# A change to a kernel

A Trainium2 kernel in Tile. Each change is traced through the code before it is run; then its result is given, and at the end why.

## The inputs

From the reference program:

~~~python
D_MODEL = 1024
BATCH = 1
SEQ = 512
DEPTH = 2
CHUNK = 64
N_MIXERS = 2
N_ATTN_LAYERS = (DEPTH + 1) // 2
N_REC_LAYERS = DEPTH // 2
N_HEADS = 16
HEAD_DIM = D_MODEL // N_HEADS
LEFT_CHUNKS = 8
BAND_CHUNKS = LEFT_CHUNKS + 1
BAND = BAND_CHUNKS * CHUNK
MAX_REL_DIST = 128
N_REL = 2 * MAX_REL_DIST + 1
NEG_INF = -1e30
D_RNN = D_MODEL
N_RG_BLOCKS = 8
RG_BLOCK = D_RNN // N_RG_BLOCKS
CONV_WIDTH = 4
RG_C = 8.0
D_FF = 4 * D_MODEL
RMS_EPS = 1e-6
kernel_name = "hybrid_chunk_attn_rglru_trunk"
_drawn_inputs = setup_inputs
def setup_inputs(seed: int = 0) -> dict:
    key = jax.random.key(seed)
    ks = jax.random.split(key, 20)
    nrm = lambda k, shape, s: jax.random.normal(k, shape, jnp.float32) * s
    x = jax.random.normal(ks[0], (BATCH, SEQ, D_MODEL), jnp.float32)
    norm_mix = 1.0 + nrm(ks[1], (DEPTH, D_MODEL), 0.05)
    norm_mlp = 1.0 + nrm(ks[2], (DEPTH, D_MODEL), 0.05)
    attn_w_qkv = nrm(ks[3], (N_ATTN_LAYERS, D_MODEL, 3 * D_MODEL), D_MODEL ** -0.5)
    attn_w_o = nrm(ks[4], (N_ATTN_LAYERS, D_MODEL, D_MODEL), D_MODEL ** -0.5)
    attn_rel_bias = nrm(ks[5], (N_ATTN_LAYERS, N_HEADS, N_REL), 0.2)
    rec_w_in = nrm(ks[6], (N_REC_LAYERS, D_MODEL, 2 * D_RNN), D_MODEL ** -0.5)
    rec_b_in = nrm(ks[7], (N_REC_LAYERS, 2 * D_RNN), 0.02)
    rec_conv_w = nrm(ks[8], (N_REC_LAYERS, CONV_WIDTH, D_RNN), CONV_WIDTH ** -0.5)
    rec_conv_b = nrm(ks[9], (N_REC_LAYERS, D_RNN), 0.02)
    rec_w_ga = nrm(ks[10], (N_REC_LAYERS, N_RG_BLOCKS, RG_BLOCK, RG_BLOCK), RG_BLOCK ** -0.5)
    rec_b_ga = nrm(ks[11], (N_REC_LAYERS, N_RG_BLOCKS, RG_BLOCK), 0.02)
    rec_w_gx = nrm(ks[12], (N_REC_LAYERS, N_RG_BLOCKS, RG_BLOCK, RG_BLOCK), RG_BLOCK ** -0.5)
    rec_b_gx = nrm(ks[13], (N_REC_LAYERS, N_RG_BLOCKS, RG_BLOCK), 0.02)
    a0 = jax.random.uniform(ks[14], (N_REC_LAYERS, D_RNN), jnp.float32, 0.81, 0.998)
    s0 = a0 ** (1.0 / RG_C)
    rec_a_param = jnp.log(s0) - jnp.log1p(-s0)
    rec_w_o = nrm(ks[15], (N_REC_LAYERS, D_RNN, D_MODEL), D_RNN ** -0.5)
    rec_b_o = nrm(ks[16], (N_REC_LAYERS, D_MODEL), 0.02)
    mlp_w1 = nrm(ks[17], (DEPTH, D_MODEL, D_FF), D_MODEL ** -0.5)
    mlp_w2 = nrm(ks[18], (DEPTH, D_FF, D_MODEL), D_FF ** -0.5)
    norm_final = 1.0 + nrm(ks[19], (D_MODEL,), 0.05)
    return {"x": x, "norm_mix": norm_mix, "norm_mlp": norm_mlp,
            "attn_w_qkv": attn_w_qkv, "attn_w_o": attn_w_o, "attn_rel_bias": attn_rel_bias,
            "rec_w_in": rec_w_in, "rec_b_in": rec_b_in, "rec_conv_w": rec_conv_w,
            "rec_conv_b": rec_conv_b, "rec_w_ga": rec_w_ga, "rec_b_ga": rec_b_ga,
            "rec_w_gx": rec_w_gx, "rec_b_gx": rec_b_gx, "rec_a_param": rec_a_param,
            "rec_w_o": rec_w_o, "rec_b_o": rec_b_o,
            "mlp_w1": mlp_w1, "mlp_w2": mlp_w2, "norm_final": norm_final}
def setup_inputs(seed=0):
    import zlib
    import numpy as np
    out = dict(_drawn_inputs(seed))
    spreads = {}
    factors = {'rec_b_ga': 34.979, 'rec_b_gx': 8.0, 'rec_b_o': 4.962}
    for name, (base, spread) in spreads.items():
        noise = np.random.default_rng([zlib.crc32(name.encode()), seed]).standard_normal(out[name].shape)
        drawn = base * np.exp(spread * noise) if base else spread * noise
        out[name] = __import__('jax').numpy.asarray(drawn.astype(out[name].dtype))
    for name, factor in factors.items():
        out[name] = (out[name] * factor).astype(out[name].dtype)
    return out
~~~

## The kernel

This version passes the check below.

~~~python
from contextlib import ExitStack
import numpy as np
import concourse.bass as bass
import concourse.tile as tile
from concourse import mybir
from concourse._compat import with_exitstack
from concourse.masks import make_identity
F32 = mybir.dt.float32
F32R = mybir.dt.float32r
AF = mybir.ActivationFunctionType
ALU = mybir.AluOpType
P = 128
T = 512
D = 1024
KT = D // P
NH = 16
HD = 64
U = 256
EPS = 1e-6
NEG = -1e30
FILL = 7.6
WARM = 10
FIRST = ((0, 1), (1, 1), (2, 1), (3, 1), (4, 2), (6, 2))
C_MIX0, C_MLP0, C_MIX1, C_MLP1, C_FIN = 0, 8, 16, 24, 32
C_BIN, C_CW, C_CB, C_BGA, C_BGX, C_AP, C_BO = 40, 56, 88, 96, 104, 112, 120
def f(ap):
    return ap.bitcast(F32)
@with_exitstack
def trunk(ctx: ExitStack, tc: tile.TileContext, xT, cols, win, wqkv, wo, rwin, rga, rgx, rwo, w1, w2, out):
    nc = tc.nc
    V, S, G, PE = nc.vector, nc.scalar, nc.gpsimd, nc.tensor
    per = ctx.enter_context(tc.tile_pool(name="per", bufs=1))
    wraw = ctx.enter_context(tc.tile_pool(name="wraw", bufs=3))
    wsp = ctx.enter_context(tc.tile_pool(name="wsp", bufs=5))
    acts = ctx.enter_context(tc.tile_pool(name="acts", bufs=1))
    wk = ctx.enter_context(tc.tile_pool(name="wk", bufs=1))
    ps = ctx.enter_context(tc.tile_pool(name="ps", bufs=4, space=bass.MemoryType.PSUM))
    def mmp(name):
        return ps.tile([P, T], F32, name=name, tag="mm")
    def atp(name):
        return ps.tile([P, T], F32, name=name, tag="at")
    cst = per.tile([P, P], F32, name="cst")
    hT = []
    def residual(name):
        both = [per.tile([P, 4, T], F32, name=f"{name}{i}", tag=f"hx{i}") for i in range(2)]
        hT[:] = [both[k // 4][:, k % 4] for k in range(KT)]
    residual("x")
    hnH = [acts.tile([P, T], F32R, name=f"hnH{k}") for k in range(KT)]
    hnL = [acts.tile([P, T], F32R, name=f"hnL{k}") for k in range(KT)]
    ident = per.tile([P, P], F32, name="ident")
    ones = per.tile([P, P], F32, name="ones")
    onesR = per.tile([P, P], F32R, name="onesR")
    epsb = per.tile([P, 1], F32, name="epsb")
    spare = per.tile([P, 1], F32, name="spare")
    rt = per.tile([P, 4], F32, name="rt")
    sp4 = per.tile([P, KT], F32, name="sp4")
    sp8 = per.tile([P, KT], F32, name="sp8")
    nbin = per.tile([P, KT], F32, name="nbin")
    cbias = per.tile([P, KT], F32, name="cbias")
    nc.sync.dma_start(hT[0], xT[0:P, :])
    nc.scalar.dma_start(cst, cols)
    G.memset(epsb, EPS)
    G.memset(ones, 1.0)
    make_identity(nc, ident)
    V.tensor_copy(onesR, ones)
    def after(ins, first):
        tc.add_manual_dep(
            ins.ins, first.ins.name,
            mybir.DependencyInfo(mybir.DependencyClass.NoSync, mybir.DependencyReason.DATA), reason="order",
        )
    plan = []
    state = {"next": 0, "ready": [], "ahead": 4, "stop": None, "more": None, "units": 0}
    raws, start_ = {}, []
    def fetch():
        i = state["next"]
        state["next"] += 1
        kind, nk, srcs = plan[i]
        pool = wsp
        if state["more"] is not None:
            pool = state["more"] if state["units"] % 8 >= 5 else wsp
            state["units"] += 1
        H = pool.tile([P, 1024], F32R, name=f"wh{i}", tag="wh")
        L = pool.tile([P, 1024], F32R, name=f"wl{i}", tag="wl")
        n = 1024
        if kind == "plain":
            n = nk * sum(src.shape[1] for src in srcs)
            raw = wraw.tile([P, 1024], F32, name=f"wr{i}", tag="wr")
            rv = raw[:, :n].rearrange("p (k c) -> p k c", k=nk)
            c0 = 0
            for n_, src in enumerate(srcs):
                w = src.shape[1]
                queue = nc.scalar if i == 0 and n_ else nc.sync
                queue.dma_start(rv[:, :, c0 : c0 + w], src.rearrange("(k p) c -> p k c", p=P))
                c0 += w
        else:
            if kind == "11":
                for name, src in zip(("11", "21", "22", "12"), srcs):
                    raws[name] = state["raw"].tile([P, 1024], F32, name=f"b{name}_{i}", tag=f"b{name}")
                    nc.sync.dma_start(raws[name].rearrange("p (k c) -> p k c", k=4), src.rearrange("(k p) c -> p k c", p=P))
            for name, at_, with_ in (("s1", "21", "22"), ("s2", "22", "11"), ("s4", "12", "22")):
                if kind == name:
                    if kind == "s1":
                        V.tensor_add(raws["11"], raws["11"], raws["21"])
                    V.tensor_add(raws[at_], raws[at_], raws[with_])
            raw = raws[{"s1": "21", "s2": "22", "s3": "11", "s4": "12"}.get(kind, kind)]
        if i:
            S.copy(H[:, :n], raw[:, :n])
        else:
            start_.append(V.tensor_copy(H[:, :n], raw[:, :n]))
        low = V.tensor_sub(L[:, :n], raw[:, :n], f(H[:, :n]))
        if not i:
            start_.append(low)
        state["ready"].append((nk, H[:, :n].rearrange("p (k c) -> p k c", k=nk), L[:, :n].rearrange("p (k c) -> p k c", k=nk)))
    def prefetch(n):
        while len(state["ready"]) < n and state["next"] < len(plan) and state["next"] != state["stop"]:
            fetch()
    def want(n):
        prefetch(n + state["ahead"])
        got = [state["ready"].pop(0) for _ in range(n)]
        nk = got[0][0]
        return (lambda k, c: got[k // nk][1][:, k % nk, c]), (lambda k, c: got[k // nk][2][:, k % nk, c])
    def add(src, r0, c0, nk):
        for h in range(0, nk, 4):
            plan.append(("plain", 4, [src[r0 + h * P : r0 + (h + 4) * P, c0 : c0 + U]]))
    def add_qk(p):
        for part in range(2):
            plan.append(("plain", KT, [wqkv[:, part * D + p * P : part * D + (p + 1) * P]]))
    def add_v(g):
        for k0 in range(0, KT, 2):
            plan.append(("plain", 2, [wqkv[k0 * P : (k0 + 2) * P, 2 * D + g * T : 2 * D + (g + 1) * T]]))
    for k0, nk in FIRST:
        plan.append(("plain", nk, [wqkv[k0 * P : (k0 + nk) * P, part * D : part * D + U] for part in range(2)]))
    add_v(0), add_qk(2), add_qk(3), add_qk(4), add_v(1), add_qk(5), add_qk(6), add_qk(7)
    for r in (0, T):
        for u in range(4):
            add(wo, r, u * U, 4)
    starts = []
    def add_mlp(layer):
        starts.append(len(plan))
        for g in range(9):
            if g == 0:
                add(w1[layer], 0, 0, KT)
                add(w1[layer], 0, U, KT)
                continue
            if g < 8:
                rows, cs = (slice(0, T), slice(T, D)), (slice(g * T, g * T + U), slice(g * T + U, (g + 1) * T))
                srcs = [w1[layer][rows[k], cs[c]] for k, c in ((0, 0), (0, 1), (1, 1), (1, 0))]
                up_ = [(kind, 4, srcs) for kind in ("11", "s1", "12", "22", "s2", "s4", "s3")]
            else:
                up_ = []
            dn = [("plain", 4, [w2[layer][(g - 1) * T : g * T, u * U : (u + 1) * U]]) for u in range(4)]
            if up_:
                plan.extend(up_[0:2] + dn[0:1] + up_[2:3] + dn[1:2] + up_[3:5] + dn[2:3] + up_[5:7] + dn[3:4])
            else:
                plan.extend(dn)
    add_mlp(0)
    for u in range(8):
        add(rwin, 0, u * U, KT)
    for h in range(2):
        for u in range(2):
            add(rwo, h * T, u * U, 4)
    for u in range(2, 4):
        add(rwo, 0, u * U, KT)
    add_mlp(1)
    state["stop"] = starts[0] + 4
    def mm3(acc, WH, WL, XH, XL, start, stop):
        PE.matmul(acc, WH, XH, start=start, stop=False)
        PE.matmul(acc, WH, XL, start=False, stop=False)
        PE.matmul(acc, WL, XH, start=False, stop=stop)
    def project(accs, cols_, WH, WL, xs, mid=None):
        for k, (XH, XL) in enumerate(xs):
            if mid and k == len(xs) // 2:
                mid()
            for acc, c in zip(accs, cols_):
                mm3(acc, WH(k, c), WL(k, c), XH, XL, k == 0, k == len(xs) - 1)
    LO, HI = slice(0, U), slice(U, T)
    class Norm:
        def __init__(self, name, gain, c0=0, n=T, late=False, flat=False):
            self.name, self.gain, self.acc, self.last, self.c, self.n = name, gain, None, None, slice(c0, c0 + n), n
            self.late, self.flat = late, flat
        def split(self, k):
            g = cst[:, self.gain + k : self.gain + k + 1]
            S.activation(hnH[k], hT[k], AF.Copy, scale=g)
            return V.scalar_tensor_tensor(hnL[k], hT[k], g, f(hnH[k]), ALU.mult, ALU.subtract)
        def square(self, k, apart=False):
            if self.acc is None:
                self.acc = wk.tile([P, T], F32, name=f"{self.name}acc", tag="nacc")[:, : self.n]
                S.activation(self.acc, hT[k][:, self.c], AF.Square)
            else:
                sq = wk.tile([P, T], F32, name=f"{self.name}sq{k}", tag="nsq", bufs=2)[:, : self.n]
                if apart:
                    V.tensor_mul(sq, hT[k][:, self.c], hT[k][:, self.c])
                    self.last = sq
                    return
                S.activation(sq, hT[k][:, self.c], AF.Square)
                V.tensor_add(self.acc, self.acc, sq)
        def feed(self, k):
            if k == 0:
                tc.keep_in_program_order(S.activation(spare, epsb, AF.Sqrt))
            self.split(k)
            if not self.late:
                self.square(k)
        def sums(self):
            nt = self.n // P
            ss = atp(f"{self.name}ss")
            if self.flat:
                PE.matmul(ss, ones, self.acc, start=True, stop=True)
                self.r = wk.tile([P, T], F32, name=f"{self.name}r", tag="nr")
                S.activation(self.r, ss, AF.Sqrt, bias=epsb, scale=1.0 / D)
                V.reciprocal(self.r, self.r)
                return
            parts = [self.acc] if self.last is None else [self.acc, self.last]
            for n, part in enumerate(parts):
                for t in range(nt):
                    PE.matmul(
                        ss[:, 2 * t : 2 * t + 2], part[:, t * P : (t + 1) * P], ones[:, 0:2],
                        start=n == 0 and t == 0, stop=n == len(parts) - 1, skip_group_check=True,
                    )
            S.activation(rt[:, :nt], ss[:, 0 : 2 * nt : 2], AF.Sqrt, bias=epsb, scale=1.0 / D)
            V.reciprocal(rt[:, :nt], rt[:, :nt])
        def rstd(self):
            if self.flat:
                return self.r
            nt = self.n // P
            row = atp(f"{self.name}row")
            for t in range(nt):
                PE.matmul(row[:, t * P : (t + 1) * P], rt[:, t : t + 1].to_broadcast([P, P]), ident, start=True, stop=True)
            if self.last is not None:
                return row[:, : self.n]
            r = wk.tile([P, T], F32, name=f"{self.name}r", tag="nr")[:, : self.n]
            S.copy(r, row[:, : self.n])
            return r
    n0 = Norm("n0", C_MIX0)
    nm1 = Norm("nm1", C_MLP0, late=True, flat=True)
    with ExitStack() as actx:
        ab = actx.enter_context(tc.tile_pool(name="ab", bufs=1))
        a2 = actx.enter_context(tc.tile_pool(name="a2", bufs=2))
        ao = actx.enter_context(tc.tile_pool(name="ao", bufs=6))
        q, kk, vt, biases, oHL, oT = {}, {}, {}, {}, {}, {}
        HALF = (slice(0, HD), slice(HD, P))
        def bias_of(g):
            b = ab.tile([P, 4, T], F32, name=f"bias{g}", tag="bias")
            nc.sync.dma_start(b[:, :, 2 * P :], win[4 * g : 4 * g + 4].rearrange("h p j -> p h j"))
            for h in range(4):
                G.tensor_copy(b[:, h, 0 : 2 * P], b[:, h, 2 * P : 2 * P + 1].to_broadcast([P, 2 * P]))
            G.memset(b[0:HD, :, T - HD :], NEG)
            biases[g] = b
        def q_out(p, acc):
            tmp = a2.tile([P, T], F32, name=f"tq{p}", tag="tmp")
            V.scalar_tensor_tensor(tmp, acc, HD**-0.5, r0, ALU.mult, ALU.mult)
            for hh in range(2):
                own, oth = HALF[hh], HALF[1 - hh]
                t_ = ab.tile([P, T], F32R, name=f"q{p}{hh}", tag=f"q{hh}", bufs=2)
                S.copy(t_[own], tmp[own])
                V.tensor_sub(t_[oth], tmp[own], f(t_[own]))
                q[2 * p + hh] = t_
        def k_out(p, acc):
            tmp = a2.tile([P, T], F32, name=f"tk{p}", tag="tmp")
            V.tensor_mul(tmp, acc, r0)
            for hh in range(2):
                own, oth = HALF[hh], HALF[1 - hh]
                kh = ab.tile([P, T], F32R, name=f"kh{p}{hh}", tag=f"kh{hh}", bufs=2)
                kl = ab.tile([P, T], F32R, name=f"kl{p}{hh}", tag=f"kl{hh}", bufs=2)
                S.copy(kh[own], tmp[own])
                V.tensor_sub(kl[own], tmp[own], f(kh[own]))
                nc.sync.dma_start(f(kh[oth]), f(kh[own]))
                nc.sync.dma_start(f(kl[oth]), f(kl[own]))
                kk[2 * p + hh] = (kh, kl)
        def qk_steps(p, out_):
            WH, WL = want(1)
            acc = mmp(f"qk{p}{out_.__name__}")
            c = slice(0, P)
            for k in range(KT):
                mm3(acc, WH(k, c), WL(k, c), hnH[k], hnL[k], k == 0, k == KT - 1)
                yield 2
            out_(p, acc)
        def v_steps(g):
            WH, WL = want(4)
            for i in range(2):
                pool, tag = (per, f"hx{i}") if g == 0 else (ab, f"v{i}")
                vt[2 * g + i] = pool.tile([P, 4, 2, 4, HD], F32R, name=f"v{2 * g + i}", tag=tag)
            c = slice(0, T)
            for t in range(4):
                acc = (atp if g == 0 and t < 2 else mmp)(f"v{g}{t}")
                ts_ = slice(t * P, (t + 1) * P)
                for k in range(KT):
                    mm3(acc, hnH[k][:, ts_], hnL[k][:, ts_], WH(k, c), WL(k, c), k == 0, k == KT - 1)
                    yield 2
                for i in range(2):
                    av = acc[:, i * U : (i + 1) * U].rearrange("p (j h d) -> p j h d", j=2, h=2)
                    v = vt[2 * g + i]
                    for hh in range(2):
                        S.activation(v[:, t, :, 3 * hh, :], av[:, :, hh, :], AF.Copy, scale=rt[:, t : t + 1])
                        V.scalar_tensor_tensor(
                            v[:, t, :, 1 + hh, :], av[:, :, hh, :], rt[:, t : t + 1],
                            f(v[:, t, :, 3 * hh, :]), ALU.mult, ALU.subtract,
                        )
        def wo_steps(pairs, ncols, last):
            for u in range(D // ncols):
                WH, WL = want(1)
                for i in range(ncols // P):
                    m = u * (ncols // P) + i
                    acc = mmp(f"wo{pairs[0]}{m}")
                    c = slice(i * P, (i + 1) * P)
                    for n, p in enumerate(pairs):
                        mm3(acc, WH(n, c), WL(n, c), *oHL[p], n == 0, n == len(pairs) - 1)
                        yield 2
                    V.tensor_add(hT[m], acc, hT[m])
                    if last:
                        nm1.feed(m)
        seg = [0, P, 3 * P, 6 * P]
        pseg = [(0, 512), (512, 384), (1024, 256), (896, 128)]
        pts, pHL = {}, {}
        def score(h):
            kh, kl = kk[h]
            s0, s1, s2 = atp(f"s0{h}"), atp(f"s1{h}"), atp(f"s2{h}")
            sc = [s0[:, 0:P], s0[:, P : 3 * P], s1[:, : 3 * P], s2]
            pt = a2.tile([P, 10 * P], F32, name=f"p{h}", tag="p")
            mx = a2.tile([P, 4], F32, name=f"mx{h}", tag="mx")
            sm = a2.tile([P, 4], F32, name=f"sm{h}", tag="sm")
            b = biases[h // 4]
            for t in range(4):
                n = (t + 1) * P
                PE.matmul(sc[t], q[h][:, t * P : n], kl[:, :n], start=True, stop=False)
                PE.matmul(sc[t], q[h][:, t * P : n], kh[:, :n], start=False, stop=True)
            for t in range(4):
                n = (t + 1) * P
                V.tensor_tensor_reduce(
                    out=pt[:, seg[t] : seg[t] + n], in0=sc[t], in1=b[:, h % 4, T - n :],
                    scale=1.0, scalar=-3.0e38, op0=ALU.add, op1=ALU.max, accum_out=mx[:, t : t + 1],
                )
            V.tensor_scalar(mx, mx, -1.0, None, ALU.mult)
            for t in range(4):
                n = (t + 1) * P
                S.activation(
                    pt[:, seg[t] : seg[t] + n], pt[:, seg[t] : seg[t] + n], AF.Exp,
                    bias=mx[:, t : t + 1], accum_out=sm[:, t : t + 1],
                )
            V.reciprocal(sm, sm)
            for t in range(4):
                n = (t + 1) * P
                V.tensor_scalar(pt[:, seg[t] : seg[t] + n], pt[:, seg[t] : seg[t] + n], sm[:, t : t + 1], None, ALU.mult)
            pts[h] = pt
        def turn(h):
            pt = pts.pop(h)
            x0, x1, x2 = atp(f"x0{h}"), atp(f"x1{h}"), atp(f"x2{h}")
            dst = {(0, t): (x0, t * P) for t in range(4)}
            dst.update({(1, t): (x1, (t - 1) * P) for t in range(1, 4)})
            dst.update({(2, t): (x2, (t - 2) * P) for t in range(2, 4)})
            dst[3, 3] = (x1, 3 * P)
            for kt in (0, 1, 3, 2):
                for t in range(kt, 4):
                    b, c = dst[kt, t]
                    PE.transpose(b[:, c : c + P], pt[:, seg[t] + kt * P : seg[t] + (kt + 1) * P], ident)
            pH = a2.tile([P, 10 * P], F32R, name=f"pH{h}", tag="pH")
            pL = a2.tile([P, 10 * P], F32R, name=f"pL{h}", tag="pL")
            for b, c, n in ((x0, 0, T), (x1, T, T), (x2, 2 * T, 2 * P)):
                S.copy(pH[:, c : c + n], b[:, :n])
                V.tensor_sub(pL[:, c : c + n], b[:, :n], f(pH[:, c : c + n]))
            pHL[h] = (pH, pL)
        def weigh(h):
            pH, pL = pHL.pop(h)
            p, hh = h // 2, h % 2
            oa = mmp(f"oa{h}")
            for kt in range(4):
                c, n = pseg[kt]
                vv = vt[p // 2][:, kt, p % 2, 2 * hh : 2 * hh + 2, :].rearrange("p s d -> p (s d)")
                PE.matmul(oa[:, T - n :], vv, pL[:, c : c + n], start=kt == 0, stop=False)
                PE.matmul(oa[:, T - n :], vv, pH[:, c : c + n], start=False, stop=kt == 3)
            own, oth = HALF[hh], HALF[1 - hh]
            if hh == 0:
                oT[p] = a2.tile([P, T], F32, name=f"o{p}", tag="o", bufs=1)
            ax = a2.tile([P, T], F32, name=f"ax{h}", tag="ax", bufs=1)
            S.copy(ax[own], oa[oth])
            V.tensor_add(oT[p][own], oa[own], ax[own])
            if hh == 1:
                oH = ao.tile([P, T], F32R, name=f"oH{p}", tag="oH")
                oL = ao.tile([P, T], F32R, name=f"oL{p}", tag="oL")
                S.copy(oH, oT[p])
                V.tensor_sub(oL, oT[p], f(oH))
                oHL[p] = (oH, oL)
        warm = atp("warm")
        for i in range(WARM):
            PE.matmul(warm[:, :P], ones, ones, start=True, stop=True)
        accs = [mmp(f"qk0{i}") for i in range(4)]
        for k0, nk in FIRST:
            if k0 == 0:
                fetch()
                tc.keep_in_program_order(S.activation(spare, epsb, AF.Sqrt))
            for k in range(k0, k0 + nk):
                if k:
                    nc.sync.dma_start(hT[k], xT[k * P : (k + 1) * P, :])
                low = n0.split(k)
                if k < 2:
                    after(low, start_[k])
            if k0:
                fetch()
        for k in range(KT):
            n0.square(k)
        for k0, nk in FIRST:
            WH, WL = want(1)
            for k in range(k0, k0 + nk):
                if k == KT - 2:
                    n0.sums()
                if k == KT - 1:
                    r0 = n0.rstd()
                cs = [slice(i * P, (i + 1) * P) for i in range(4)]
                if k == 0:
                    for W, X in ((WH, hnH[0]), (WH, hnL[0]), (WL, hnH[0])):
                        for acc, c in zip(accs, cs):
                            PE.matmul(acc, W(0, c), X, start=W is WH and X is hnH[0], stop=False)
                    continue
                for acc, c in zip(accs, cs):
                    mm3(acc, WH(k - k0, c), WL(k - k0, c), hnH[k], hnL[k], False, k == KT - 1)
        bias_of(0)
        for i in range(2):
            q_out(i, accs[i])
            k_out(i, accs[2 + i])
        def qk(p):
            return [(f"q{p}", qk_steps(p, q_out), ("s", 2 * p - 3)), (f"k{p}", qk_steps(p, k_out), ("s", 2 * p - 3))]
        def vv_(g):
            return [(f"v{g}", v_steps(g), ("w", -1))]
        def wo_(name, pairs, ncols, last):
            return [(name, wo_steps(pairs, ncols, last), ("w", 2 * pairs[-1] + 1))]
        queue = vv_(0) + qk(2) + qk(3) + qk(4) + vv_(1) + qk(5) + qk(6) + qk(7)
        queue += wo_("woA", (0, 1, 2, 3), U, False) + wo_("woB", (4, 5, 6, 7), U, True)
        at = {"s": -1, "w": -1}
        credit = [0]
        def step():
            try:
                credit[0] -= next(queue[0][1])
            except StopIteration:
                queue.pop(0)
        def fill(n):
            credit[0] = min(credit[0], 3) + n
            while credit[0] > 0 and queue and at[queue[0][2][0]] >= queue[0][2][1]:
                step()
        def need(name):
            while any(name == item[0] for item in queue):
                step()
        for _ in range(2 * KT):
            step()
        for i in range(NH + 2):
            if i < NH:
                if i % 4 == 0 and i > 0:
                    bias_of(i // 4)
                if i >= 4:
                    need(f"k{i // 2}")
                score(i)
                at["s"] = i
            fill(FILL)
            if 0 <= i - 1 < NH:
                turn(i - 1)
            fill(FILL)
            if 0 <= i - 2 < NH:
                if i == 15:
                    need("woA")
                need(f"v{(i - 2) // 8}")
                weigh(i - 2)
                if i == 9:
                    residual("h")
                    for k in range(KT):
                        nc.sync.dma_start(hT[k], xT[k * P : (k + 1) * P, :])
                at["w"] = i - 2
            fill(FILL)
        need("woB")
    def constants(behind):
        ap = cst[:, C_AP : C_AP + KT]
        e, ng, zz, z2 = (per.tile([P, KT], F32, name=f"sp{i}") for i in range(4))
        after(V.tensor_scalar(ng, ap, -1.0, None, ALU.mult), behind)
        V.tensor_tensor(e, ap, ng, ALU.max)
        S.activation(e, e, AF.Exp, scale=-1.0)
        V.tensor_scalar(zz, e, 2.0, None, ALU.add)
        V.reciprocal(zz, zz)
        V.tensor_mul(zz, zz, e)
        V.tensor_mul(z2, zz, zz)
        V.tensor_scalar(sp4, z2, 1.0 / 17.0, 1.0 / 15.0, ALU.mult, ALU.add)
        for c in (13.0, 11.0, 9.0, 7.0, 5.0, 3.0, 1.0):
            V.tensor_mul(sp4, sp4, z2)
            V.tensor_scalar(sp4, sp4, 1.0 / c, None, ALU.add)
        V.tensor_mul(sp4, sp4, zz)
        V.tensor_scalar(ng, ng, 0.0, 4.0, ALU.max, ALU.mult)
        V.scalar_tensor_tensor(sp4, sp4, 8.0, ng, ALU.mult, ALU.add)
        V.tensor_scalar(sp8, sp4, -2.0, None, ALU.mult)
        after(V.tensor_scalar(nbin, cst[:, C_BIN : C_BIN + KT], -1.0, None, ALU.mult), behind)
        after(V.tensor_add(cbias, cst[:, C_CW : C_CW + KT], cst[:, C_CW + KT : C_CW + 2 * KT]), behind)
        for tap in (2, 3):
            V.tensor_add(cbias, cbias, cst[:, C_CW + tap * KT : C_CW + (tap + 1) * KT])
        V.tensor_mul(cbias, cbias, cst[:, C_BIN : C_BIN + KT])
        V.tensor_add(cbias, cbias, cst[:, C_CB : C_CB + KT])
    PAIR = (slice(0, P), slice(P, 2 * P))
    def mlp(ly, norm, nxt, halves):
        with ExitStack() as mctx:
            pool = lambda name, bufs: mctx.enter_context(tc.tile_pool(name=f"{name}{ly}", bufs=bufs))
            sr, wx, tp, cp, zp = pool("sr", 1), pool("wx", 3), pool("t", 1), pool("c", 1), pool("z", 2)
            state.update(raw=sr, more=wx, units=0, ahead=6, stop=starts[ly + 1] + 4 if ly + 1 < len(starts) else None)
            z, r, tH, tL = {}, [], [], []
            def sums_of(k):
                g, g2 = (cst[:, norm.gain + j : norm.gain + j + 1] for j in (k, k + 4))
                a = wk.tile([P, T], F32, name=f"ha{ly}{k}", tag="nsq", bufs=2)
                S.activation(a, hT[k], AF.Copy, scale=g)
                H = tp.tile([P, 4, U], F32R, name=f"tH{ly}{k}", tag=f"tH{k}")
                L = tp.tile([P, 4, U], F32R, name=f"tL{ly}{k}", tag=f"tL{k}")
                raw = zp.tile([P, 2, T], F32, name=f"ht{ly}{k}", tag=("zH0", "zH1", "zL0", "zL1")[k])
                raw = raw.rearrange("p i (j c) -> p (i j) c", j=2)
                V.tensor_sub(raw[:, 3], a[:, LO], a[:, HI])
                V.scalar_tensor_tensor(raw[:, 2], hT[k + 4][:, HI], g2, a[:, HI], ALU.mult, ALU.subtract)
                V.tensor_add(raw[:, 1], raw[:, 2], a[:, LO])
                V.scalar_tensor_tensor(raw[:, 0], hT[k + 4][:, LO], g2, raw[:, 1], ALU.mult, ALU.subtract)
                S.copy(H[:, 2:4], raw[:, 2:4])
                V.tensor_sub(L[:, 2:4], raw[:, 2:4], f(H[:, 2:4]))
                S.activation(H[:, 0:2], raw[:, 0:2], AF.Copy, scale=-1.0)
                V.scalar_tensor_tensor(L[:, 0:2], raw[:, 0:2], -1.0, f(H[:, 0:2]), ALU.mult, ALU.subtract)
                tH.append(H)
                tL.append(L)
            own = lambda k0, c: [(hnH[k0 + k][:, c], hnL[k0 + k][:, c]) for k in range(4)]
            sum_ = lambda n: [(tH[k][:, n], tL[k][:, n]) for k in range(4)]
            B11, B21, B22 = own(0, LO), own(4, LO), own(4, HI)
            def product(acc, xs):
                WH, WL = want(1)
                for j in range(2):
                    for k, (XH, XL) in enumerate(xs):
                        mm3(acc[:, j * U : (j + 1) * U], WH(k, PAIR[j]), WL(k, PAIR[j]), XH, XL, k == 0, k == 3)
            def pair(acc):
                return acc.rearrange("p (j c) -> p j c", j=2)
            def square(g, n, c):
                S.activation(c, c, AF.Square)
                zH = zp.tile([P, 2, T], F32R, name=f"zH{ly}{g}{n}", tag=f"zH{n}")
                zL = zp.tile([P, 2, T], F32R, name=f"zL{ly}{g}{n}", tag=f"zL{n}")
                S.copy(zH, c)
                V.tensor_sub(zL, c, f(zH))
                for i in range(2):
                    z[g, 2 * n + i] = (zH[:, i], zL[:, i])
            def relu2(g, n, c, op):
                ins = V.scalar_tensor_tensor(c, c, 0.0, r[0][:, None, :].to_broadcast([P, 2, T]), op, ALU.mult)
                square(g, n, c)
                if (ly, g, n) == (0, 3, 1):
                    constants(ins)
            def up(g):
                acc = {}
                def one(n, xs):
                    acc[n] = atp(f"p{n}{ly}{g}")
                    product(acc[n], xs)
                    acc[n] = pair(acc[n])
                cA = cp.tile([P, 2, T], F32, name=f"cA{ly}{g}", tag="cA")
                cB = cp.tile([P, 2, T], F32, name=f"cB{ly}{g}", tag="cB")
                w = pair(wk.tile([P, T], F32, name=f"w{ly}{g}", tag="nsq", bufs=2))
                one("1", B11)
                S.copy(w, acc["1"])
                yield
                one("5", t1)
                yield
                one("2", B21)
                V.tensor_add(cA[:, :, LO], acc["2"], w)
                yield
                one("4", t4)
                yield
                one("6", t2)
                V.tensor_add(w, acc["6"], w)
                V.tensor_add(cA[:, :, HI], acc["5"], w)
                yield
                one("3", B22)
                V.tensor_add(cA[:, :, HI], acc["3"], cA[:, :, HI])
                relu2(g, 0, cA, ALU.max)
                yield
                one("7", t3)
                V.tensor_add(w, acc["7"], w)
                V.tensor_add(cB[:, :, LO], acc["4"], w)
                V.tensor_add(cB[:, :, HI], acc["5"], w)
                relu2(g, 1, cB, ALU.min)
                yield
            held = {}
            def down(g, m):
                if m % 2 == 0:
                    held[0] = want(1)
                WH, WL = held[0]
                acc = mmp(f"d{ly}{g}{m}")
                project([acc], [PAIR[m % 2]], WH, WL, [z[g, k] for k in range(4)])
                V.tensor_add(hT[m], acc, hT[m])
                if g == 7:
                    nxt(m)
            xs = [(hnH[k], hnL[k]) for k in range(KT)]
            for k in range(KT):
                norm.square(k)
            for k in range(4):
                sums_of(k)
            cs = [cp.tile([P, 2, T], F32, name=f"c{n}{ly}0", tag=f"c{n}") for n in "AB"]
            for n in range(2):
                WH, WL = want(2)
                accs = [mmp(f"u{ly}{2 * n + i}") for i in range(2)]
                if n == 0:
                    project(accs, PAIR, WH, WL, xs)
                    norm.sums()
                    first = accs
                    continue
                for i in range(2):
                    project(accs[i : i + 1], PAIR[i : i + 1], WH, WL, xs)
                    if i == 0:
                        r.append(norm.rstd())
                        for j in range(2):
                            V.scalar_tensor_tensor(cs[0][:, j], first[j], 0.0, r[0], ALU.max, ALU.mult)
                        square(0, 0, cs[0])
                    V.scalar_tensor_tensor(cs[1][:, i], accs[i], 0.0, r[0], ALU.max, ALU.mult)
                square(0, 1, cs[1])
            t4, t2, t3, t1 = (sum_(n) for n in range(4))
            for g in range(1, 8):
                m = 0
                for n, _ in enumerate(up(g)):
                    for _ in range((0, 2, 1, 1, 1, 1, 2)[n]):
                        down(g - 1, m)
                        m += 1
            state.update(more=None, ahead=4)
            if not halves:
                for m in range(KT):
                    down(7, m)
                return
            ws = [want(1) for u in range(4)]
            tc.keep_in_program_order(S.activation(spare, epsb, AF.Sqrt))
            norms = [Norm(f"nf{h}", C_FIN, h * U, U) for h in range(2)]
            def finish(nf):
                nf.sums()
                rf = nf.rstd()
                for m in range(0, KT, 2):
                    o = sr.tile([P, 1024], F32, name=f"{nf.name}o{m}", tag=("b11", "b21", "b22", "b12")[m // 2])
                    o = o[:, :T].rearrange("p (i c) -> p i c", i=2)
                    for i in range(2):
                        g = cst[:, C_FIN + m + i : C_FIN + m + i + 1]
                        V.scalar_tensor_tensor(o[:, i], hT[m + i][:, nf.c], g, rf, ALU.mult, ALU.mult)
                        if nf.last is not None and m == 0:
                            (nc.sync, nc.scalar)[i].dma_start(out[i * P : (i + 1) * P, nf.c], o[:, i])
                    if nf.last is None or m:
                        nc.sync.dma_start(out[m * P : (m + 2) * P, nf.c].rearrange("(k p) c -> p k c", p=P), o)
            for h, nf in enumerate(norms):
                for m in range(KT):
                    acc = mmp(f"d{ly}7{m}{h}")[:, :U]
                    WH, WL = ws[m // 2]
                    project([acc], [PAIR[m % 2]], WH, WL, [(z[7, k][0][:, nf.c], z[7, k][1][:, nf.c]) for k in range(4)])
                    V.tensor_add(hT[m][:, nf.c], acc, hT[m][:, nf.c])
                    nf.square(m, h == 1 and m == KT - 1)
                    if h and m == 1:
                        finish(norms[0])
            finish(norms[1])
    n1 = Norm("n1", C_MIX1, flat=True)
    mlp(0, nm1, n1.feed, False)
    nm2 = Norm("nm2", C_MLP1, late=True, flat=True)
    with ExitStack() as rctx:
        rb = rctx.enter_context(tc.tile_pool(name="rb", bufs=1))
        r2 = rctx.enter_context(tc.tile_pool(name="r2", bufs=2))
        rd = rctx.enter_context(tc.tile_pool(name="rd", bufs=1))
        xs = [(hnH[k], hnL[k]) for k in range(KT)]
        rg, ix, gd = {}, {}, {}
        gates, rr, tabled = {}, [], []
        def table(ins):
            if tabled:
                tc.add_manual_dep(
                    ins.ins, tabled[-1].ins.name,
                    mybir.DependencyInfo(mybir.DependencyClass.NoSync, mybir.DependencyReason.DATA), reason="table",
                )
            tabled.append(ins)
        def gate_weights(u):
            graw = r2.tile([P, 2, 2, P], F32, name=f"graw{u}", tag="graw")
            gH = r2.tile([P, 2, 2, P], F32R, name=f"gH{u}", tag="gH")
            gL = r2.tile([P, 2, 2, P], F32R, name=f"gL{u}", tag="gL")
            for n, src in enumerate((rga, rgx)):
                nc.sync.dma_start(graw[:, n], src[2 * u : 2 * u + 2].rearrange("n c e -> c n e"))
            S.copy(gH, graw)
            V.tensor_sub(gL, graw, f(gH))
            gates[u] = (gH, gL)
        def conv(c, acc):
            xp = r2.tile([P, T + 4], F32, name=f"xp{c}", tag="xp")
            V.tensor_mul(xp[:, 3 : T + 3], acc, rr[0])
            V.tensor_copy(xp[:, 0:3], nbin[:, c : c + 1].to_broadcast([P, 3]))
            xc = r2.tile([P, T], F32, name=f"xc{c}", tag="xc", bufs=4)
            S.activation(xc, xp[:, 0:T], AF.Identity, bias=cbias[:, c : c + 1], scale=cst[:, C_CW + c : C_CW + c + 1])
            for tap in range(1, 4):
                w = cst[:, C_CW + 8 * tap + c : C_CW + 8 * tap + c + 1]
                V.scalar_tensor_tensor(xc, xp[:, tap : tap + T], w, xc, ALU.mult, ALU.add)
            xcH = r2.tile([P, T], F32R, name=f"xcH{c}", tag="xcH")
            xcL = r2.tile([P, T], F32R, name=f"xcL{c}", tag="xcL")
            S.copy(xcH, xc)
            V.tensor_sub(xcL, xc, f(xcH))
            return xc, xcH, xcL
        def gate(c, xc, xcH, xcL):
            gH, gL = gates[c // 2]
            ga, gx = atp(f"ga{c}"), atp(f"gx{c}")
            mm3(ga, gH[:, 0, c % 2], gL[:, 0, c % 2], xcH, xcL, True, True)
            mm3(gx, gH[:, 1, c % 2], gL[:, 1, c % 2], xcH, xcL, True, True)
            rg[c] = rb.tile([P, T], F32, name=f"rg{c}")
            ix[c] = rb.tile([P, T], F32, name=f"ix{c}")
            table(S.activation(rg[c], ga, AF.Sigmoid, bias=cst[:, C_BGA + c : C_BGA + c + 1]))
            table(S.activation(ix[c], gx, AF.Sigmoid, bias=cst[:, C_BGX + c : C_BGX + c + 1]))
            V.tensor_mul(ix[c], ix[c], xc)
        def decay(cs):
            for c in cs:
                ts[c] = r2.tile([P, T], F32, name=f"t{c}", tag="t", bufs=4)
                table(S.activation(ts[c], rg[c], AF.Tanh, scale=sp4[:, c : c + 1]))
                table(S.activation(rg[c], rg[c], AF.Exp, scale=sp8[:, c : c + 1]))
            for c in cs:
                ss[c] = r2.tile([P, T], F32, name=f"s{c}", tag="s", bufs=4)
                table(S.activation(ss[c], ts[c], AF.Sqrt))
        def scan(c):
            t, s_ = ts[c], ss[c]
            V.scalar_tensor_tensor(t, rg[c], 1.0, t, ALU.add, ALU.mult)
            V.tensor_scalar(t, t, -1.0, 1.0, ALU.mult, ALU.add)
            V.scalar_tensor_tensor(s_, rg[c], 1.0, s_, ALU.add, ALU.mult)
            V.tensor_mul(ix[c], s_, ix[c])
            V.tensor_tensor_scan(ix[c], t, ix[c], 0.0, ALU.mult, ALU.add)
        def y_out(c, acc):
            y = r2.tile([P, T + 4], F32, name=f"y{c}", tag="xp")[:, :T] if c % 2 else r2.tile([P, T], F32, name=f"y{c}", tag="xc", bufs=4)
            V.tensor_mul(y, acc, rr[0])
            table(S.activation(y, y, AF.Gelu_apprx_tanh, bias=cst[:, C_BIN + KT + c : C_BIN + KT + c + 1]))
            V.tensor_mul(y, y, ix[c])
            gH = rd.tile([P, T], F32R, name=f"gdH{c}")
            gL = rd.tile([P, T], F32R, name=f"gdL{c}")
            S.copy(gH, y)
            V.tensor_sub(gL, y, f(gH))
            gd[c] = (gH, gL)
        cv, ys, ts, ss = {}, {}, {}, {}
        gate_weights(0)
        for u in range(4):
            WH, WL = want(2)
            for i in range(2):
                c = 2 * u + i
                if i == 1 and u < 3:
                    gate_weights(u + 1)
                acc = mmp(f"xb{c}")
                project([acc], PAIR[i : i + 1], WH, WL, xs, (lambda: rr.append(n1.rstd())) if c == 1 else None)
                if c == 0:
                    n1.sums()
                    first = acc
                    continue
                if c == 1:
                    cv[0] = conv(0, first)
                if c >= 2:
                    gate(c - 2, *cv[c - 2])
                cv[c] = conv(c, acc)
                if c == 5:
                    decay(range(4))
        scan(0)
        for u in range(4):
            WH, WL = want(2)
            for i in range(2):
                c = 2 * u + i
                ys[c] = mmp(f"yb{c}")
                project([ys[c]], PAIR[i : i + 1], WH, WL, xs)
                if c < 2:
                    gate(c + 6, *cv[c + 6])
                    scan(c + 1)
                elif c == 2:
                    decay(range(4, KT))
                    scan(3)
                    for d in range(3):
                        y_out(d, ys[d])
                elif c == 3:
                    for d in range(4, KT):
                        scan(d)
                if c >= 3:
                    y_out(c, ys[c])
        accs = {m: (atp if m < 4 else mmp)(f"ro{m}") for m in range(KT)}
        def ro_out(m):
            V.scalar_tensor_tensor(hT[m], accs[m], cst[:, C_BO + m : C_BO + m + 1], hT[m], ALU.add, ALU.add)
            nm2.feed(m)
        for h in range(2):
            ws = [want(1) for u in range(2)]
            for k in range(4):
                for m in range(4):
                    (WH, WL), c = ws[m // 2], PAIR[m % 2]
                    mm3(accs[m], WH(k, c), WL(k, c), *gd[4 * h + k], h == 0 and k == 0, h == 1 and k == 3)
        for m in range(4):
            ro_out(m)
        for u in range(2, 4):
            WH, WL = want(2)
            for i in range(2):
                m = 2 * u + i
                project([accs[m]], PAIR[i : i + 1], WH, WL, [gd[k] for k in range(KT)])
                ro_out(m)
    mlp(1, nm2, None, True)
def kernel(**inputs):
    import concourse.bacc as _bacc
    from concourse.bass_utils import run_bass_kernel_spmd as _run
    a = {k: np.asarray(v) for k, v in inputs.items()}
    def col(v):
        return v.reshape(-1, P).T
    cols = np.concatenate(
        [col(a["norm_mix"][0]), col(a["norm_mlp"][0]), col(a["norm_mix"][1]), col(a["norm_mlp"][1]),
         col(a["norm_final"]), col(a["rec_b_in"][0]), col(a["rec_conv_w"][0]), col(a["rec_conv_b"][0]),
         col(a["rec_b_ga"][0]), col(a["rec_b_gx"][0]), col(a["rec_a_param"][0]), col(a["rec_b_o"][0])],
        axis=1,
    )
    rel = np.clip(P + np.arange(P)[:, None] - np.arange(2 * P)[None, :], -P, P) + P
    win = a["attn_rel_bias"][0][:, rel]
    arrs = {
        "xT": a["x"][0].T, "cols": cols, "win": win, "wqkv": a["attn_w_qkv"][0], "wo": a["attn_w_o"][0],
        "rwin": a["rec_w_in"][0], "rga": a["rec_w_ga"][0], "rgx": a["rec_w_gx"][0], "rwo": a["rec_w_o"][0],
        "w1": a["mlp_w1"], "w2": a["mlp_w2"],
    }
    nc = _bacc.Bacc("TRN2", target_bir_lowering=False, num_devices=1, dynamic_dma_scratch_size=1024)
    arrays, args = {}, []
    for name, v in arrs.items():
        v = np.ascontiguousarray(v)
        arrays[f"in_{name}"] = v
        args.append(nc.dram_tensor(f"in_{name}", v.shape, mybir.dt.from_np(v.dtype), kind="ExternalInput").ap())
    args.append(nc.dram_tensor("out_0", (D, T), F32, kind="ExternalOutput").ap())
    with tile.TileContext(nc) as tc:
        trunk(tc, *args)
    r = _run(nc, [arrays], core_ids=[0])
    return np.ascontiguousarray(r.results[0]["out_0"].T)[None]
~~~

## The check

Each version is built for the chip and then run in the instruction-level simulator with its race detector on. The run must end, and the outputs must be finite and agree with the reference within bounds. A version can fail by a data race, a semaphore race, a deadlock, NaN or inf, wrong values, a read of memory that it has not written, or a refusal by the build. The simulator fills memory that was never written with NaN and refuses most reads of bytes that still belong to an earlier tile. Tile gives a tile its slot at its first write; tiles of one tag take their slots in the order in which the code first writes them, while other ready work may be reordered; a deadlock over slots is found when the kernel is built. The race detector takes semaphore waits and drains, with what follows from them, as order. Queue order serves between TensorE's matmuls and transposes, except in the row-tile case below; on another engine it does not order a compute instruction's write after an earlier compute instruction's read, whatever the distance. It also counts as data races, when nothing orders them, two engines on one PSUM bank and 32-partition quadrant, reads included; two matmuls from different row tiles of one tiling mode into one bank and quadrant; and two Pool instructions in which different Q7 cores both read or both write the same 16 partitions, the cores being counted from each operand's start partition. A wait on an engine's compute instruction covers its earlier compute instructions. Most reads of SBUF or PSUM bytes last written under another tensor's name are refused, padding included.

## Change 1, to the kernel above

~~~diff
--- before.py
+++ after.py
@@ -200,12 +200,17 @@
             self.split(k)
             if not self.late:
                 self.square(k)
-        def sums(self):
+        def sums(self, room=lambda name: wk.tile([P, T], F32R, name=name, tag="nsq", bufs=2)):
             nt = self.n // P
             ss = atp(f"{self.name}ss")
             if self.flat:
-                PE.matmul(ss, ones, self.acc, start=True, stop=True)
-                self.r = wk.tile([P, T], F32, name=f"{self.name}r", tag="nr")
+                ss = ss[:, : self.n]
+                aH, aL = (room(f"{self.name}a{i}")[:, : self.n] for i in range(2))
+                S.copy(aH, self.acc)
+                V.tensor_sub(aL, self.acc, f(aH))
+                PE.matmul(ss, onesR, aH, start=True, stop=False)
+                PE.matmul(ss, onesR, aL, start=False, stop=True)
+                self.r = wk.tile([P, T], F32, name=f"{self.name}r", tag="nr")[:, : self.n]
                 S.activation(self.r, ss, AF.Sqrt, bias=epsb, scale=1.0 / D)
                 V.reciprocal(self.r, self.r)
                 return
@@ -616,9 +621,10 @@
                 return
             ws = [want(1) for u in range(4)]
             tc.keep_in_program_order(S.activation(spare, epsb, AF.Sqrt))
-            norms = [Norm(f"nf{h}", C_FIN, h * U, U) for h in range(2)]
+            norms = [Norm(f"nf{h}", C_FIN, h * U, U, flat=h == 0) for h in range(2)]
             def finish(nf):
-                nf.sums()
+                nf.sums(lambda name: cp.tile([P, 2, T], F32R, name=name, tag="cA" if name[-1] == "0" else "cB")[:, 0])
+                yield
                 rf = nf.rstd()
                 for m in range(0, KT, 2):
                     o = sr.tile([P, 1024], F32, name=f"{nf.name}o{m}", tag=("b11", "b21", "b22", "b12")[m // 2])
@@ -630,6 +636,8 @@
                             (nc.sync, nc.scalar)[i].dma_start(out[i * P : (i + 1) * P, nf.c], o[:, i])
                     if nf.last is None or m:
                         nc.sync.dma_start(out[m * P : (m + 2) * P, nf.c].rearrange("(k p) c -> p k c", p=P), o)
+                    yield
+            early = finish(norms[0])
             for h, nf in enumerate(norms):
                 for m in range(KT):
                     acc = mmp(f"d{ly}7{m}{h}")[:, :U]
@@ -637,9 +645,10 @@
                     project([acc], [PAIR[m % 2]], WH, WL, [(z[7, k][0][:, nf.c], z[7, k][1][:, nf.c]) for k in range(4)])
                     V.tensor_add(hT[m][:, nf.c], acc, hT[m][:, nf.c])
                     nf.square(m, h == 1 and m == KT - 1)
-                    if h and m == 1:
-                        finish(norms[0])
-            finish(norms[1])
+                    if h and m:
+                        next(early, None)
+            for _ in finish(norms[1]):
+                pass
     n1 = Norm("n1", C_MIX1, flat=True)
     mlp(0, nm1, n1.feed, False)
     nm2 = Norm("nm2", C_MLP1, late=True, flat=True)
~~~

### Trace

1. Hunks in order.
(a) `sums` gains `room`, defaulting to a `wk` tile `[P, T]` F32R under tag `nsq` (2 slots).
(b) The flat branch narrows `ss` to `self.n`, splits `self.acc` into `aH` and `aL`, replaces one F32 matmul by two F32R matmuls with `onesR`, and narrows `self.r` (tag `nr`).
(c) `nf0` becomes flat; `nf1` stays non-flat.
(d) `finish` becomes a generator and passes a `room` from pool `cp`, tags `cA` and `cB`.
(e) `early` is advanced at h=1, m≥1; `finish(norms[1])` is drained by a `for`.

2. Names and scope. The default lambda is made in the class body and reads `wk`, `P`, `T`, `F32R`. `wk` is a local of `trunk`, bound before the class, so the closure finds it. The lambda in `finish` reads `cp`, local to `mlp`; every advance of the generator happens inside `with ExitStack() as mctx`, so the pool is open. Names are `nf0a0` and `nf0a1`, so `name[-1]` picks `cA` then `cB`.

3. Who writes `onesR`? `V.tensor_copy(onesR, ones)` does at the start, after `G.memset(ones, 1.0)`. It is a `per` tile with its own tag, so no later tile takes its bytes. The value 1.0 is exact in a split format.

4. Operands of the new matmuls. `onesR` is `[128,128]` F32R; `aH` and `aL` are F32R, `[128,512]` for nm1, n1, nm2 and `[128,256]` for nf0. `S.copy(aH, self.acc)` and `V.tensor_sub(aL, self.acc, f(aH))` produce them the way `fetch` produces H and L: F32R outputs, F32 view read back. DVE reads two SBUF operands, both from partition 0. The output is at most 512 fp32 columns, one bank. `start=True` on the high part clears that bank's bits, then the low part adds with `stop=True`; `atp` gives the tile a bank of its own. The sum is 1·aH + 1·aL, the column total of squares on every partition, as `ones` gave before. Values agree.

5. Does narrowing `self.r` break a reader? For nm1 and nm2 `r[0]` is now a slice `[:, :512]`, and `relu2` does `r[0][:, None, :].to_broadcast([P, 2, T])`: the same shape 128×1×512 and indexing that an access pattern takes. `q_out` and `k_out` use n0, not flat. For nf0, `rf` is 256 wide against `hT[m + i][:, nf.c]` and `o[:, i]`, both 256. Shapes match.

6. The `nsq` slots for nm1, during `project` of n==0. Tag order: seven squares, four `ha` tiles, then a0, a1, then `w` of `up(1)`. ha2 and ha3 hold the two slots last; their readers are the DVE lines of `sums_of`, which need `zp` slots (2 per tag) and no PE result that comes later. So a0 and a1 get both slots, the two matmuls release them, and `w` of g=1 follows. For n1, the last users before are sq6 and sq7 of `feed`, freed by `V.tensor_add(self.acc, ...)`. For nm2, as for nm1. No cycle: aH never waits for aL's slot, and the matmuls wait only for both.

7. The `cA`/`cB` slots for nf0. `cp` has bufs=1. The earlier tenants are `cA17` and `cB17`, read last in `square(7, 0/1, c)` by `S.copy(zH, c)` and the `tensor_sub`. These finish before `down` of group 7 can read z, so both slots are free well before h=1. The new tiles are written and read only over `[:, 0, :256]`; no byte of the old name is read. Sizes equal the old tenants' (F32 and F32R are both 4 bytes), so no space grows.

8. The sharpest question: `nacc` has one slot, and `nf1.square(0)` at h=1, m=0 is the first write of `nf1acc`, coded before the first `next(early)` at m=1. The last readers of `nf0acc` are now `S.copy(aH, ...)` on ACT and the DVE subtraction; previously they were PE matmuls. The blocked ACT write `S.activation(self.acc, ..., AF.Square)` thus stands in the code ahead of the ACT copy that must free its slot. Would it hold the copy back? They belong to different tags: `nacc` against `cA`. The stated order binds only first writes of one tag; other ready work may be reordered. The copy needs nf0acc complete (its eighth addition is at h=0, m=7) and slot `cA`, both available, so it is ready while the square is not.

9. Does an explicit dependency tie the two? `tc.keep_in_program_order(S.activation(spare, epsb, AF.Sqrt))` precedes both and names neither; `table` and `after` are not called here. The DVE side is alike: `V.tensor_add(self.acc, self.acc, sq)` for nf1 waits for nf1acc, and the subtraction for aL has no edge to it. Its inputs are nf0acc and aH. So copy, subtraction, release of nf0acc, then nf1acc: no cycle among data and slot edges. That the kernel pins ACT order by `table` and DVE order by `after` suggests that the same-engine order of other ready work is otherwise movable. What remains is a risk, since the scheduler itself is not printed.

10. PE side of that place. The nf0 sum matmuls wait for aH and aL, and those wait for nothing on PE past h=0. `ss` takes one of four `at` banks, whose up(7) tenants were read out by DVE and ACT. The flat `rstd` takes no `row` bank. Sqrt reads `ss` after the matmul through Tile's semaphores.

11. Generator by hand. m=1: `sums` up to the first `yield`. m=2: `rstd`, output pair 0, yield. m=3, 4, 5: pairs 2, 4, 6. m=6: the generator ends and `next(early, None)` swallows it; m=7 the same. Four output DMAs for nf0, rows 0 to 1023, columns 0 to 255: all written. nf1 drains entirely through the `for`.

12. Lifetimes in the output. `nf.last` is None for nf0, so each pair goes out on sync; nf1 has `last` set at m=7. The `b11`, `b21`, `b22`, `b12` tags are written by nf0 first, then nf1, which waits on the DMA. `hT[m][:, HI]` is updated at h=1 while nf0 reads the LO half: disjoint columns.
`nr`: nf0r follows nm2r, whose last reader is `relu2(7, 1, ...)`, long before; nf1 takes `row` and no `nr`. `rt` is now used by nf1 alone at the end.

13. Weighing. Values, shapes, banks and output coverage hold. The riskiest new access is the ACT copy out of `nf0acc` behind the blocked first write of `nf1acc`; the split's own destination under tag `cA`, free since group 7, lets it go ahead under the stated reordering rule. Should that fail, a build-time deadlock over slots would be met first. The forecast is a pass.

Verdict before the run: it passes the check (chance of passing: 82 in 100).

### Result

The version passed the check. It also gave the right result on a Trainium2 chip.

## Why change 1 passed

A near version deadlocked:

~~~text
DeadlockException: Deadlock detected!
Tile nf1acc_9814 (needed by I-9815, InstActivation from kernel.py::188) is waiting for a slot of tag 'nacc' of pool 'wk' (bufs=1); all of that tag's slots are held by nf0acc_9679.
Tile nf0a1_9835 (needed by I-9837, InstTensorTensor from kernel.py::210) is waiting for a slot of tag 'nsq' of pool 'wk' (bufs=2); all of that tag's slots are held by nf0a0_9834, nf1sq1_9830.
If the tiles on a line above must be live at the same time, raise bufs= for their tag or give some of them another tag.
  line 813, in kernel: with tile.TileContext(nc) as tc:
~~~

From that version to this one:

~~~diff
--- before.py
+++ after.py
@@ -201,10 +201,10 @@
             if not self.late:
                 self.square(k)
-        def sums(self):
+        def sums(self, room=lambda name: wk.tile([P, T], F32R, name=name, tag="nsq", bufs=2)):
             nt = self.n // P
             ss = atp(f"{self.name}ss")
             if self.flat:
                 ss = ss[:, : self.n]
-                aH, aL = (wk.tile([P, T], F32R, name=f"{self.name}a{i}", tag="nsq", bufs=2)[:, : self.n] for i in range(2))
+                aH, aL = (room(f"{self.name}a{i}")[:, : self.n] for i in range(2))
                 S.copy(aH, self.acc)
                 V.tensor_sub(aL, self.acc, f(aH))
@@ -624,5 +624,5 @@
             norms = [Norm(f"nf{h}", C_FIN, h * U, U, flat=h == 0) for h in range(2)]
             def finish(nf):
-                nf.sums()
+                nf.sums(lambda name: cp.tile([P, 2, T], F32R, name=name, tag="cA" if name[-1] == "0" else "cB")[:, 0])
                 yield
                 rf = nf.rstd()
~~~

The weak place is the end of `mlp(1, nm2, None, True)`. At h=1 `nf1acc` needs the one `nacc` slot, which `nf0acc` holds until `V.tensor_sub(aL, self.acc, f(aH))` has read it. By then the code has already written `nf1.square(0)` and `nf1.square(1)`, since `next(early, None)` first runs at m=1, after `nf.square`.

In the near version `aH` and `aL` came from `tag="nsq", bufs=2`. The message gives the cycle. `nf1sq1` and `nf0a0` hold both slots, so I-9837, likely that `tensor_sub`, gets none for `nf0a1`. From the code, `nf1sq1` is freed by `V.tensor_add(self.acc, self.acc, sq)`, which needs `nf1acc`. That waits for `nf0acc`, which waits for I-9837.

The lines that differ pass `room`, so the two halves go to `tag="cA" if name[-1] == "0" else "cB"` in `cp`. Those slots last held the group-7 `cA` and `cB`, read in `square` before group 7's `down`. The subtraction therefore waits on nothing of `nf1`, and `nf0acc` is released. The default on `nsq` stays for `nm1`, `n1` and `nm2`, where no later norm's square is coded before the split.

The deciding rule, slots taken at first write and in code order within a tag, comes from the check's text; the message confirms the cycle.

The trace in hindsight. The forecast was right. Steps 7 to 9 decided it: `cA` and `cB` are free, and the copy and the subtraction need only `nf0acc`, `aH` and those slots, although `nf1acc` is blocked.

One count in step 8 is off: `square` starts `nf0acc` with an activation at m=0, so the addition at h=0, m=7 is the seventh, not the eighth; the argument does not depend on it. 

Steps 8, 9 and 13 rested in part on unprinted scheduler behaviour, that the ready copy may pass the blocked square. The pass settles that doubt for this build.

Step 13 named the copy as the riskiest access. In the near version the copy's target `nf0a0` had its slot; the stuck instruction was the one needing `nf0a1`, which is the subtraction. Step 9 had covered it. The trace did not mention that `nf1sq1` would compete under `nsq`.

To carry over. When a change makes a reader of a single-slot accumulator need a scratch slot, check whether the next accumulator's users, coded earlier, take slots of that scratch tag. If they do, wait on the accumulator and leave too few slots for the reader, the tags form a cycle.
